# Even-layer mixer step: order of the ScalarE square, split of the first dense matmul stretches on TensorE, and unrolled ScalarE and VectorE step loops

A Trainium2 kernel in raw Bass, reviewed for correctness before it was run.

## The reference

~~~python
import math
import jax, jax.numpy as jnp
from jax import lax
import numpy as np
D_MODEL = 2048
BATCH = 1
SEQ = 256
DEPTH = 2
N_EVEN = (DEPTH + 1) // 2
N_ODD = DEPTH // 2
EPS = 1e-6
DA_WIDTH = D_MODEL // 2
DA_HEADS = 8
DA_HEAD_DIM = DA_WIDTH // DA_HEADS // 2
DA_V_DIM = 2 * DA_HEAD_DIM
ROPE_DIM = DA_HEAD_DIM // 4
ROPE_THETA = 500000.0
Q_BLOCK = 128
RW_WIDTH = D_MODEL // 2
RW_HEAD = 64
RW_HEADS = RW_WIDTH // RW_HEAD
DECAY_LORA = 64
AAA_LORA = 64
GATE_LORA = 32
RW_IN = 3 * RW_WIDTH + DECAY_LORA + AAA_LORA + GATE_LORA
RW_GN_EPS = 64e-5
EVEN_IN = 3 * DA_WIDTH + RW_IN
EVEN_OUT = DA_WIDTH + RW_WIDTH
HG_EXPAND = 128
HG_HEADS = D_MODEL // HG_EXPAND
HG_HEAD_DIM = D_MODEL // HG_HEADS
HG_CHUNK = 64
ODD_IN = 4 * D_MODEL
FFN_HIDDEN = -(-8 * D_MODEL // (3 * 256)) * 256
kernel_name = "hybrid_diffattn_rwkv7_hgrn2_swiglu"
def rms_norm(x, g, eps=EPS):
    xf = x.astype(jnp.float32)
    y = xf * lax.rsqrt(jnp.mean(xf * xf, axis=-1, keepdims=True) + eps)
    return (y * g).astype(x.dtype)
def partial_rope(x, cos, sin):
    half = ROPE_DIM // 2
    x1, x2, xp = x[..., :half], x[..., half:ROPE_DIM], x[..., ROPE_DIM:]
    return jnp.concatenate([x1 * cos - x2 * sin, x2 * cos + x1 * sin, xp], axis=-1).astype(x.dtype)
def diff_attention(qa, ka, va, lam_vec, subln_g, lam_init):
    B, S, _ = qa.shape
    pos = jnp.arange(S, dtype=jnp.float32)
    inv_freq = 1.0 / (ROPE_THETA ** (jnp.arange(0, ROPE_DIM, 2, dtype=jnp.float32) / ROPE_DIM))
    ang = pos[:, None] * inv_freq[None, :]
    cos = jnp.cos(ang)[:, None, None, :]
    sin = jnp.sin(ang)[:, None, None, :]
    q = partial_rope(qa.reshape(B, S, DA_HEADS, 2, DA_HEAD_DIM), cos, sin).transpose(0, 2, 3, 1, 4)
    k = partial_rope(ka.reshape(B, S, DA_HEADS, 2, DA_HEAD_DIM), cos, sin).transpose(0, 2, 3, 1, 4)
    v = va.reshape(B, S, DA_HEADS, DA_V_DIM).transpose(0, 2, 1, 3)
    lf = lam_vec.astype(jnp.float32)
    lam = jnp.exp(jnp.sum(lf[0] * lf[1])) - jnp.exp(jnp.sum(lf[2] * lf[3])) + lam_init
    scale = DA_HEAD_DIM ** -0.5
    outs = []
    for blk in range(S // Q_BLOCK):
        q0 = blk * Q_BLOCK
        kend = q0 + Q_BLOCK
        s = jnp.einsum('bhcqd,bhckd->bhcqk', q[:, :, :, q0:kend], k[:, :, :, :kend]).astype(jnp.float32) * scale
        mask = jnp.arange(kend)[None, :] <= (q0 + jnp.arange(Q_BLOCK))[:, None]
        p = jax.nn.softmax(jnp.where(mask, s, -jnp.inf), axis=-1)
        w = p[:, :, 0] - lam * p[:, :, 1]
        outs.append(jnp.einsum('bhqk,bhkv->bhqv', w.astype(v.dtype), v[:, :, :kend]))
    o = jnp.concatenate(outs, axis=2)
    o = rms_norm(o, subln_g) * (1.0 - lam_init)
    return o.transpose(0, 2, 1, 3).reshape(B, S, DA_WIDTH)
def rwkv7_time_mix(p, mu, w0, w_up, a0, a_up, g_up, k_k, k_a, r_k, ln_w, ln_b):
    B, S, _ = p.shape
    prev = jnp.pad(p, ((0, 0), (1, 0), (0, 0)))[:, :-1]
    xm = p + (prev - p) * mu
    c = [RW_WIDTH, 2 * RW_WIDTH, 3 * RW_WIDTH, 3 * RW_WIDTH + DECAY_LORA, 3 * RW_WIDTH + DECAY_LORA + AAA_LORA]
    r, k, v, wl, al, gl = jnp.split(xm, c, axis=-1)
    w_log = -jax.nn.softplus(-(w0 + jnp.tanh(wl) @ w_up)) - 0.5
    decay = jnp.exp(-jnp.exp(w_log.astype(jnp.float32)))
    a = jax.nn.sigmoid(a0 + al @ a_up)
    g = jax.nn.sigmoid(gl) @ g_up
    heads = lambda t: t.reshape(B, S, RW_HEADS, RW_HEAD)
    kk = heads(k * k_k).astype(jnp.float32)
    kk = kk / jnp.maximum(jnp.linalg.norm(kk, axis=-1, keepdims=True), 1e-12)
    k = k * (1.0 + (a - 1.0) * k_a)
    r_h, k_h, v_h, a_h, w_h = heads(r), heads(k), heads(v), heads(a), heads(decay)
    xs = tuple(t.astype(jnp.float32).transpose(1, 0, 2, 3) for t in (r_h, w_h, k_h, v_h, kk, a_h))
    def step(state, inp):
        rt, wt, kt, vt, kkt, at = inp
        sa = jnp.einsum('bhvk,bhk->bhv', state, -kkt)
        state = state * wt[:, :, None, :] + sa[..., None] * (kkt * at)[:, :, None, :] + vt[..., None] * kt[:, :, None, :]
        return state, jnp.einsum('bhvk,bhk->bhv', state, rt)
    init = jnp.zeros((B, RW_HEADS, RW_HEAD, RW_HEAD), jnp.float32)
    _, y = lax.scan(step, init, xs)
    y = y.transpose(1, 0, 2, 3)
    mean = jnp.mean(y, axis=-1, keepdims=True)
    var = jnp.mean(jnp.square(y - mean), axis=-1, keepdims=True)
    yn = ((y - mean) * lax.rsqrt(var + RW_GN_EPS)).reshape(B, S, RW_WIDTH) * ln_w + ln_b
    bonus = (jnp.sum(r_h * k_h * r_k, axis=-1, keepdims=True) * v_h).reshape(B, S, RW_WIDTH)
    return ((yn + bonus) * g).astype(p.dtype)
def hgrn2(p, lb, norm_g):
    B, S, _ = p.shape
    q, f, i, g = jnp.split(p, 4, axis=-1)
    f = lb + (1.0 - lb) * jax.nn.sigmoid(f.astype(jnp.float32))
    log_f = jnp.log(f)
    k = 1.0 - f
    n = S // HG_CHUNK
    chunks = lambda t: t.astype(jnp.float32).reshape(B, n, HG_CHUNK, HG_HEADS, -1).transpose(1, 0, 3, 2, 4)
    mask = jnp.tril(jnp.ones((HG_CHUNK, HG_CHUNK), bool))
    def step(state, inp):
        qc, kc, ic, lfc = inp
        b = jnp.cumsum(lfc, axis=-2)
        o_inter = jnp.einsum('bhtd,bhdv->bhtv', qc * jnp.exp(b), state)
        decay = jnp.exp(jnp.where(mask[:, :, None], b[:, :, :, None, :] - b[:, :, None, :, :], -jnp.inf))
        attn = jnp.einsum('bhtd,bhsd,bhtsd->bhts', qc, kc, decay)
        o = o_inter + jnp.einsum('bhts,bhsv->bhtv', attn, ic)
        b_last = b[:, :, -1:, :]
        state = jnp.exp(b_last[:, :, 0, :])[..., None] * state + jnp.einsum('bhsd,bhsv->bhdv', kc * jnp.exp(b_last - b), ic)
        return state, o
    init = jnp.zeros((B, HG_HEADS, HG_EXPAND, HG_HEAD_DIM), jnp.float32)
    _, o = lax.scan(step, init, (chunks(q), chunks(k), chunks(i), chunks(log_f)))
    o = o.transpose(1, 0, 3, 2, 4).reshape(B, S, HG_HEADS, HG_HEAD_DIM)
    o = rms_norm(o, norm_g).reshape(B, S, D_MODEL) * jax.nn.silu(g)
    return o.astype(p.dtype)
def setup_inputs(seed: int = 0) -> dict:
    key = jax.random.key(seed)
    ks = iter(list(jax.random.split(key, 32)))
    nrm = lambda shape, scale: jax.random.normal(next(ks), shape, jnp.float32) * scale
    gain = lambda shape: 1.0 + nrm(shape, 0.02)
    D = D_MODEL
    return {
        "x": nrm((BATCH, SEQ, D), 1.0),
        "attn_norm_g": gain((DEPTH, D)),
        "ffn_norm_g": gain((DEPTH, D)),
        "final_norm_g": gain((D,)),
        "even_w_in": nrm((N_EVEN, D, EVEN_IN), D ** -0.5),
        "even_w_out": nrm((N_EVEN, EVEN_OUT, D), EVEN_OUT ** -0.5),
        "da_lambda": nrm((N_EVEN, 4, DA_HEAD_DIM), 0.1),
        "da_subln_g": gain((N_EVEN, DA_V_DIM)),
        "rw_mu": jax.random.uniform(next(ks), (N_EVEN, RW_IN), jnp.float32),
        "rw_w0": jax.random.uniform(next(ks), (N_EVEN, RW_WIDTH), jnp.float32, minval=-6.5, maxval=-1.5),
        "rw_w_up": nrm((N_EVEN, DECAY_LORA, RW_WIDTH), 0.1 * DECAY_LORA ** -0.5),
        "rw_a0": nrm((N_EVEN, RW_WIDTH), 0.1),
        "rw_a_up": nrm((N_EVEN, AAA_LORA, RW_WIDTH), 0.5 * AAA_LORA ** -0.5),
        "rw_g_up": nrm((N_EVEN, GATE_LORA, RW_WIDTH), GATE_LORA ** -0.5),
        "rw_k_k": 0.85 + nrm((N_EVEN, RW_WIDTH), 0.02),
        "rw_k_a": gain((N_EVEN, RW_WIDTH)),
        "rw_r_k": nrm((N_EVEN, RW_HEADS, RW_HEAD), 0.1),
        "rw_ln_w": gain((N_EVEN, RW_WIDTH)),
        "rw_ln_b": nrm((N_EVEN, RW_WIDTH), 0.01),
        "odd_w_in": nrm((N_ODD, D, ODD_IN), D ** -0.5),
        "odd_w_out": nrm((N_ODD, D, D), D ** -0.5),
        "hg_lower_bound": nrm((DEPTH, D), 1.0),
        "hg_norm_g": gain((N_ODD, HG_HEAD_DIM)),
        "ffn_w_gate": nrm((DEPTH, D, FFN_HIDDEN), D ** -0.5),
        "ffn_w_up": nrm((DEPTH, D, FFN_HIDDEN), D ** -0.5),
        "ffn_w_down": nrm((DEPTH, FFN_HIDDEN, D), FFN_HIDDEN ** -0.5),
    }
def reference(x, attn_norm_g, ffn_norm_g, final_norm_g, even_w_in, even_w_out, da_lambda, da_subln_g,
              rw_mu, rw_w0, rw_w_up, rw_a0, rw_a_up, rw_g_up, rw_k_k, rw_k_a, rw_r_k, rw_ln_w, rw_ln_b,
              odd_w_in, odd_w_out, hg_lower_bound, hg_norm_g, ffn_w_gate, ffn_w_up, ffn_w_down):
    s_lb = jax.nn.softmax(hg_lower_bound.astype(jnp.float32), axis=0)
    lb_all = jnp.cumsum(s_lb, axis=0) - s_lb[0]
    for layer in range(DEPTH):
        j = layer // 2
        h = rms_norm(x, attn_norm_g[layer])
        if layer % 2 == 0:
            p = h @ even_w_in[j]
            qa, ka, va = jnp.split(p[..., :3 * DA_WIDTH], 3, axis=-1)
            lam_init = 0.8 - 0.6 * math.exp(-0.3 * layer)
            a_out = diff_attention(qa, ka, va, da_lambda[j], da_subln_g[j], lam_init)
            b_out = rwkv7_time_mix(p[..., 3 * DA_WIDTH:], rw_mu[j], rw_w0[j], rw_w_up[j], rw_a0[j], rw_a_up[j],
                                   rw_g_up[j], rw_k_k[j], rw_k_a[j], rw_r_k[j], rw_ln_w[j], rw_ln_b[j])
            mix = jnp.concatenate([a_out, b_out.astype(a_out.dtype)], axis=-1) @ even_w_out[j]
        else:
            p = h @ odd_w_in[j]
            mix = hgrn2(p, lb_all[layer], hg_norm_g[j]) @ odd_w_out[j]
        x = x + mix.astype(x.dtype)
        h = rms_norm(x, ffn_norm_g[layer])
        x = x + ((jax.nn.silu(h @ ffn_w_gate[layer]) * (h @ ffn_w_up[layer])) @ ffn_w_down[layer]).astype(x.dtype)
    return rms_norm(x, final_norm_g)
_drawn_inputs = setup_inputs
def setup_inputs(seed=0):
    import zlib
    import numpy as np
    out = dict(_drawn_inputs(seed))
    spreads = {}
    factors = {'ffn_norm_g': 2.744,
     'final_norm_g': 2.94,
     'da_subln_g': 3.776,
     'rw_w_up': 8.0,
     'rw_a0': 2.874,
     'rw_k_k': 7.378,
     'rw_k_a': 5.749,
     'rw_ln_w': 6.233,
     'rw_ln_b': 8.0,
     'hg_norm_g': 7.559}
    for name, (base, spread) in spreads.items():
        noise = np.random.default_rng([zlib.crc32(name.encode()), seed]).standard_normal(out[name].shape)
        drawn = base * np.exp(spread * noise) if base else spread * noise
        out[name] = __import__('jax').numpy.asarray(drawn.astype(out[name].dtype))
    for name, factor in factors.items():
        out[name] = (out[name] * factor).astype(out[name].dtype)
    return out
~~~

## The kernel before

This version passed the check below.

Parts that the change does not touch are left out, as marked.

~~~python
from contextlib import ExitStack
import math
import numpy as np
import concourse.bass as bass
from concourse import mybir
F32 = mybir.dt.float32
F32R = mybir.dt.float32r
ACT = mybir.ActivationFunctionType
ALU = mybir.AluOpType
AX = mybir.AxisListType
P = 128
D = 2048
T = 256
KT = D // P
NRW = 8
NHG = 16
FB = 44
PASSES = (16, 16, 12)
EPS = 1e-6
GN_EPS = 64e-5
RAW, RES = 4, 2
HALF = KT // 2
LEVELS = 7
LAM_INIT = 0.8 - 0.6 * math.exp(0.0)
NEG_EXP_HALF = -math.exp(-0.5)
LOG_SHIFT = 24
C_ONES, C_HEAD, C_ROT = 0, 128, 256
C_LVL = 384
C_ID = C_LVL + LEVELS * P
C_TRI = C_ID + P
C_COS = C_TRI + 2 * P
C_SIN = C_COS + T
C_CAUSAL = C_SIN + T
C_HALF = C_CAUSAL + 3 * P
C_LOW0 = C_HALF + 6 * 64
C_IDH = C_LOW0 + 64
C_END = C_IDH + 64
P_MU, P_W0, P_A0, P_KK, P_KA, P_RK = 0, 3, 4, 5, 6, 7
NPAR = 8
G_ATT0, G_FFN0, G_ATT1, G_FFN1, G_FIN = 0, 16, 32, 48, 64
G_LB0, G_LB1 = 80, 96
G_SUB, G_HGN, G_MUW, G_MUG = 112, 113, 114, 115
G_LAM = 116
NG = G_LAM + 256
# ... lines 45 to 79 left out
def build(nc, xT, w_even, w_even_out, w_odd, w_odd_out, w_gu, w_down, consts, gains, par, par_ln, wa_up, g_up, out):
    with ExitStack() as ctx:
        def sb(name, shape, dt=F32):
            return ctx.enter_context(nc.sbuf_tensor(name, shape, dt))
        def sem(name):
            return ctx.enter_context(nc.semaphore(name))
# ... lines 86 to 97 left out
        ARENA = 16273
# ... lines 99 to 122 left out
        AR = take(2, 2, P)
# ... lines 124 to 126 left out
        LTR = take(4, 2 * P)
        KTR = take(4, 2 * P)
        TT = take(4, 2, 64)
# ... lines 130 to 166 left out
        DD = take(8, T)
        XX = take(8, T)
        AM = take(6, T)
# ... lines 170 to 192 left out
        HALVES = (slice(0, 64), slice(64, P))
# ... lines 194 to 212 left out
        acc = [ctx.enter_context(nc.psum_tensor(f"acc{i}", [P, 512], F32)) for i in range(2)]
        pm = ctx.enter_context(nc.psum_tensor("mixer_banks", [P, 6 * 512], F32))
# ... lines 215 to 222 left out
        S = {}
# ... lines 224 to 243 left out
        class Block:
            def __init__(self, base, i=None, step=0, kt=KT, narrow=False):
                self.kt, self.narrow = kt, narrow
                self.n = base if i is None else base + step * i
# ... lines 248 to 313 left out
        EARLY = 6
        TAIL = (NRW - 1, KT - 1)
        FIRST = EARLY + 1
        ORDER = [f for r in range(KT - EARLY) for f in ((r, EARLY + r) if r < EARLY else (EARLY + r,))]
        LOWRANK = 0
        EVEN = 2
        EVEN_OUT = EVEN + 6 * NRW
        FFN = []
        n = EVEN_OUT + KT + 1
        for layer in range(2):
# ... lines 324 to 328 left out
            if layer == 0:
                ODD = n
                ODD_OUT = ODD + 4 * NHG
                n = ODD_OUT + KT
        TOTAL = n
        def even_block(j, i=None):
            return lambda u: Block(EVEN + 6 * j + 6 + u, i, 12, narrow=True)
        def evacuated(eng, n):
# ... lines 337 to 388 left out
        def _(pool):
            def scale(n, dst, done):
                evacuated(pool, n)
                pool.tensor_tensor(dst, dst, nrs, ALU.mult).then_inc(S[done], 1)
            def add_squares(m, rounds):
                pool.memset(nss, 0.0).then_inc(S["sq_sum"], 1)
                with pool.Fori(0, rounds) as i:
                    for u in range(4):
                        pool.wait_ge(S["sq"], m * KT + 4 * i + u + 1)
                        pool.wait_ge(S["sq_sum"], m * (KT + 1) + 4 * i + u + 1)
                        pool.tensor_tensor(nss, nss, nsq[:, u], ALU.add).then_inc(S["sq_sum"], 1)
            def even_step(j, more=True):
                pool.wait_ge(evac_done, 6 * j + 9)
                pool.wait_ge(S["at_end"], j + 1)
# ... lines 403 to 412 left out
            def ffn(layer):
                pool.wait_ge(S["norm_rstd"], 2 + 2 * layer)
                first = FB * layer
                for m, (gate_up, down) in zip(PASSES, FFN[layer]):
                    with pool.Fori(0, m // 2) as i:
                        for b in range(2):
                            scale(Block(gate_up + 2 * b, i, 4).n, gate32[:, b], "gate_scaled")
                            pool.wait_ge(S["hid_silu"], first + 2 * i + b + 1)
                            pool.tensor_tensor(sil[:, b], sil[:, b], nrs, ALU.mult).then_inc(S["hid_scaled"], 1)
# ... lines 422 to 424 left out
            pool.wait_ge(S["consts_in"], 16)
            even_step(0)
            with pool.Fori(0, 3) as i:
                for e in range(2):
                    even_step(1 + 2 * i + e)
            even_step(7, more=False)
            waits(pool, NRW + 1, "rw_end", "at_end")
            add_squares(1, KT // 4)
            ffn(0)
            pool.wait_ge(S["norm_rstd"], 3)
            for u in range(3):
                scale(ODD + u, (hf, hi, hg)[u], "hg_scaled")
            with pool.Fori(0, NHG - 1) as h:
                for u, dst in enumerate((hq, hf, hi, hg)):
                    scale(Block(ODD + 3 + u, h, 4).n, dst, "hg_scaled")
            scale(ODD + 4 * NHG - 1, hq, "hg_scaled")
            pool.wait_ge(S["hg_end"], NHG + 1)
            add_squares(3, KT // 4)
            ffn(1)
        @block.scalar
        def _(act):
            def norm(m):
                act.wait_ge(S["sq_total"], m + 1)
                act.activation(nrs, bank(0)[:, 0:T], ACT.Ln, bias=c_eps, scale=1.0 / D).then_inc(S["norm_ln"], 1)
                act.wait_ge(S["norm_ln"], m + 1)
                act.activation(nrs, nrs, ACT.Exp, scale=-0.5).then_inc(S["norm_rstd"], 1)
            def high_part(k, gain):
                act.activation(hh[:, k], x[:, k], ACT.Copy, scale=gain).then_inc(S["h_high"], 1)
            waits(act, 1, "credits")
            act.preload_act_table_set("natural_log_exp_and_others")
            act.dma_start(wa, wa_up[0]).then_inc(S["rw_par"], 16)
            act.dma_start(pj, par[0]).then_inc(S["rw_par"], 16)
            act.dma_start(gu[0:32], g_up[0]).then_inc(S["rw_late"], 16)
            act.dma_start(pln, par_ln[0]).then_inc(S["rw_late"], 16)
# ... lines 459 to 463 left out
                for k in range(4 * q, 4 * q + 4):
                    high_part(k, gn[:, G_ATT0 + k:G_ATT0 + k + 1])
            for half in range(2):
                Block(LOWRANK + 1).high(act, half)
            for q in range(4):
                act.activation(sq_all[:, 4 * q:4 * q + 4], x[:, 4 * q:4 * q + 4], ACT.Square).then_inc(S["sq"], 4)
            act.wait_ge(S["lam_dve"], 3)
            act.activation(lamt[:, 2:4], lamt[:, 0:2], ACT.Exp).then_inc(S["lam_act"], 1)
            for half in range(2):
                Block(LOWRANK + 2).high(act, half)
            norm(0)
            for half in range(2):
                Block(LOWRANK + 3).high(act, half)
            act.wait_ge(S["low_mixed"], 2)
            act.activation(thw[0:64], xm[0:64, 0], ACT.Tanh).then_inc(S["low_acts"], 1)
            act.activation(thw[64:128], xm[64:128, 0], ACT.Copy).then_inc(S["low_acts"], 1)
            act.activation(sgl[0:32], xm[0:32, 1], ACT.Sigmoid).then_inc(S["low_acts"], 1)
            act.wait_ge(S["lam_dve"], 1)
            act.activation(hlb, homl, ACT.Sigmoid).then_inc(S["lam_act"], 1)
            act.wait_ge(S["low_acts"], 3)
            def even_step(j, block, more=True):
                def high(half):
                    block(half // 2).high(act, half % 2)
                high(2)
                act.wait_ge(S["rw_za"], j + 1)
                act.activation(lw, bank(5)[:, 0:T], ACT.Sigmoid, bias=pj[:, P_W0:P_W0 + 1]).then_inc(S["rw_sig"], 1)
                act.activation(ag, bank(0)[:, 0:T], ACT.Sigmoid, bias=pj[:, P_A0:P_A0 + 1]).then_inc(S["rw_a"], 1)
                act.preload_act_table_set("natural_log_exp_and_others")
                high(3)
                act.wait_ge(S["rw_xv"], j + 1)
                act.activation(d3[:, 2], xm[:, 1], ACT.Square, scale=pj[:, P_KK:P_KK + 1]).then_inc(S["rw_sq"], 1)
                act.wait_ge(S["rw_b"], 2 * j + 2)
                act.wait_ge(S["rw_mid"], 2 * j + 2)
                for c in range(2):
                    act.activation(e1[:, c], b_sum[:, c], ACT.Exp, bias=nbm[:, c:c + 1]).then_inc(S["rw_e1"], 1)
                    act.activation(e2[:, c], b_sum[:, c, 1:], ACT.Exp, bias=pbm[:, c:c + 1], scale=-1.0).then_inc(S["rw_e2"], 1)
                act.activation(ebm, pbm[:, 1:2], ACT.Exp).then_inc(S["rw_ebm"], 1)
                high(4)
                act.wait_ge(S["rw_ssmax"], j + 1)
                act.activation(rn, d3[:, 2], ACT.Ln, scale=2.0 ** LOG_SHIFT).then_inc(S["rw_ssln"], 1)
                act.wait_ge(S["rw_ssln"], j + 1)
                act.activation(rn, rn, ACT.Exp, scale=-0.5, bias=c_shift).then_inc(S["rw_rn"], 1)
                act.wait_ge(S["rw_vt"], j + 1)
                act.activation(flat(Vn), bank(4)[:, 256:512], ACT.Copy).then_inc(S["rw_vn"], 1)
                high(5)
                if more:
                    waits(act, j + 1, "rw_rk", "rw_t1", "rw_kk", "rw_sq", "rw_a")
                    act.dma_start(wa, wa_up[j + 1]).then_inc(S["rw_par"], 16)
                    act.dma_start(pj, par[j + 1]).then_inc(S["rw_par"], 16)
                act.wait_ge(S["rw_LTR"], 2 * j + 2)
                for r in HALVES:
                    act.activation(Ld[r], LTR[r, :, r], ACT.Copy).then_inc(S["rw_L"], 1)
                high(6)
                high(7)
                def z_copy(l):
                    rows = slice(0, P) if l < LEVELS - 1 else HALVES[1]
                    act.wait_ge(S["rw_Z"], 6 * j + l)
                    act.activation(flat(Zs)[rows], bank(2)[rows, 0:256], ACT.Copy).then_inc(S["rw_Zs"], 1)
                z_copy(1)
                act.wait_ge(S["at_nb"], j + 1)
                for q, cols in enumerate((slice(0, P), slice(P, 3 * P))):
                    for c in range(2):
                        n = 2 * q + c
                        act.activation(prob[:, c, cols], prob[:, c, cols], ACT.Exp, bias=anb[:, n:n + 1], scale=0.125,
                                       accum_out=asum[:, n:n + 1]).then_inc(S["at_p"], 1)
                high(8)
# ... lines 530 to 539 left out
                for q in range(2):
                    act.activation(on[:, q], bank(3)[:, q * P:(q + 1) * P], ACT.Square, accum_out=ass[:, q:q + 1]).then_inc(S["at_ss"], 1)
                act.wait_ge(S["at_ss"], 2 * j + 2)
                act.activation(aln, ass, ACT.Ln, scale=1.0 / P, bias=c_eps).then_inc(S["at_ln"], 1)
                act.wait_ge(S["at_ln"], j + 1)
                act.activation(ars, aln, ACT.Exp, scale=-0.5, bias=c_ln08).then_inc(S["at_rs"], 1)
                high(11)
                z_copy(5)
# ... lines 548 to 551 left out
                act.wait_ge(S["rw_R0"], j + 1)
                act.activation(nR[:, 0], bank(5)[:, 256:384], ACT.Copy, scale=-1.0).then_inc(S["rw_nR0"], 1)
                act.wait_ge(S["rw_U0"], j + 1)
                act.activation(Us[:, 0], bank(5)[:, 384:512], ACT.Copy).then_inc(S["rw_Us0"], 1)
                act.wait_ge(S["rw_R1"], j + 1)
                act.activation(nR[:, 1], bank(1)[:, 0:P], ACT.Copy, scale=-1.0).then_inc(S["rw_nR1"], 1)
                act.wait_ge(S["rw_U1"], j + 1)
                act.activation(Us[:, 1], bank(2)[:, 0:P], ACT.Copy).then_inc(S["rw_Us1"], 1)
                high(13)
                act.wait_ge(S["rw_yc"], j + 1)
                act.activation(ysq, yc, ACT.Square).then_inc(S["rw_ysq"], 1)
                act.wait_ge(S["rw_yvar"], j + 1)
                act.activation(yrs, yvar, ACT.Ln, scale=1.0 / 64, bias=c_gn).then_inc(S["rw_yln"], 1)
                act.wait_ge(S["rw_yln"], j + 1)
                act.activation(yrs, yrs, ACT.Exp, scale=-0.5).then_inc(S["rw_yrs"], 1)
                act.preload_act_table_set("sigmoid_and_others")
                act.wait_ge(S["rw_yT"], j + 1)
                act.wait_ge(S["rw_late"], 32 * j + 32)
                act.activation(yT, bank(1)[:, 256:512], ACT.Identity, scale=pln[:, 0:1], bias=pln[:, 1:2]).then_inc(S["rw_yTs"], 1)
                if more:
                    waits(act, j + 1, "rw_yTs", "rw_g")
                    act.dma_start(gu[0:32], g_up[j + 1]).then_inc(S["rw_late"], 16)
                    act.dma_start(pln, par_ln[j + 1]).then_inc(S["rw_late"], 16)
            for u in range(5):
                for half in range(2):
                    Block(EVEN + u + 2).high(act, half)
            act.preload_act_table_set("sigmoid_and_others")
            even_step(0, even_block(0))
            with act.Fori(0, 3) as i:
                for e in range(2):
                    even_step(1 + 2 * i + e, even_block(1 + e, i))
            even_step(7, even_block(7), more=False)
            def square(base, norm=None, gain=None):
                at_end = base + KT == TOTAL
                if norm is None:
                    with act.Fori(0, KT // 4) as i:
                        for u in range(4):
                            for half in range(2):
                                Block(base + 2 + u, i, 4).high(act, half)
                    return
                act.preload_act_table_set("natural_log_exp_and_others")
                for k in range(KT):
                    for half in range(2 if base + k + 2 < TOTAL else 0):
                        Block(base + k + 2).high(act, half)
                    Block(base + k).wait_evacuated(act)
                    if gain is not None:
                        high_part(k, gn[:, gain + k:gain + k + 1])
                    act.wait_ge(S["sq_sum"], norm * (KT + 1) + k - 2)
                    act.activation(nsq[:, k % 4], x[:, k], ACT.Square).then_inc(S["sq"], 1)
            def ffn(layer, gain):
                norm(1 + 2 * layer)
                first = 0
                for m, (gate_up, down) in zip(PASSES, FFN[layer]):
                    with act.Fori(0, m // 2) as i:
                        for b in range(2):
                            for half in range(2):
                                Block(gate_up + 2 * b + 2, i, 4).high(act, half)
                            act.wait_ge(S["gate_scaled"], FB * layer + first + 2 * i + b + 1)
                            act.activation(sil[:, b], gate32[:, b], ACT.Silu).then_inc(S["hid_silu"], 1)
# ... lines 611 to 618 left out
            for at, f in enumerate(ORDER):
# ... lines 620 to 627 left out
                act.wait_ge(S["sq_sum"], KT + 1 + at - 2)
                act.activation(nsq[:, at % 4], x[:, f], ACT.Square).then_inc(S["sq"], 1)
            ffn(0, G_ATT1)
            norm(2)
            def gates():
                act.activation(fs, hf, ACT.Sigmoid).then_inc(S["hg_sig"], 1)
                act.activation(gsig, hg, ACT.Sigmoid).then_inc(S["hg_sig"], 1)
            def odd_step(h, last=False):
                blocks = [Block(ODD + 4 + u, h, 4) for u in range(5)]
                act.preload_act_table_set("natural_log_exp_and_others")
                act.wait_ge(S["hg_par"], 2 * h + 2)
                act.wait_ge(S["hg_sig"], 2 * h + 1)
                act.activation(lf, fs, ACT.Ln, scale=hpar[:, 1:2], bias=hpar[:, 0:1]).then_inc(S["hg_lf"], 1)
                blocks[1].high(act, 0)
                act.wait_ge(S["hg_iT"], h + 1)
                act.activation(flat(In), bank(5)[:, 0:256], ACT.Copy).then_inc(S["hg_In"], 1)
                blocks[1].high(act, 1)
                act.wait_ge(S["hg_D"], 13 * h + 7)
                act.activation(DD[:, 7], DD[:, 0], ACT.Exp, scale=-1.0).then_inc(S["hg_E"], 1)
                act.wait_ge(S["hg_E"], 3 * h + 1)
                act.activation(DD[:, 0:4], DD[:, 0:4], ACT.Exp).then_inc(S["hg_E"], 1)
# ... lines 649 to 658 left out
                for q in range(2):
                    act.activation(hon[:, q], bank(5)[:, 256 + q * P:256 + (q + 1) * P], ACT.Square,
                                   accum_out=ass[:, q:q + 1]).then_inc(S["hg_ss"], 1)
                act.wait_ge(S["hg_ss"], 2 * h + 2)
                act.activation(aln, ass, ACT.Ln, scale=1.0 / P, bias=c_eps).then_inc(S["hg_ln"], 1)
                act.wait_ge(S["hg_ln"], h + 1)
                act.activation(ars, aln, ACT.Exp, scale=-0.5).then_inc(S["hg_rs"], 1)
                if not last:
                    blocks[4].high(act, 1)
# ... lines 668 to 683 left out
        def _(dve):
# ... lines 685 to 722 left out
            for n in range(2):
# ... lines 724 to 727 left out
                dve.wait_ge(evac_done, n + 3)
                dve.tensor_tensor(d3[:, n], r3[:, n, 0:T], r3[:, n, 1:], ALU.subtract).then_inc(S["dve_once"], 1)
                dve.wait_ge(S["dve_once"], n + 3)
                dve.scalar_tensor_tensor(xm[:, n], d3[:, n], gn[:, G_MUW + n:G_MUW + n + 1], r3[:, n, 1:],
                                         ALU.mult, ALU.add).then_inc(S["low_mixed"], 1)
                Block(LOWRANK + n + 2).low(dve, 1)
            def residual(this, k, count):
# ... lines 735 to 737 left out
                dve.tensor_tensor(x[:, k], x[:, k], b, ALU.add).then_inc(evac_done, 1)
            def even_step(j, block, more=True):
                def low(half):
                    block(half // 2).low(dve, half % 2)
                def evacuate(u):
# ... lines 743 to 745 left out
                    if 0 <= u < 3:
                        dve.wait_ge(S["rw_xv"], j + 1)
                    elif u in (3, 4):
                        dve.wait_ge(S["at_rot"], j + 1)
# ... lines 750 to 753 left out
                dve.wait_ge(S["rw_par"], 32 * j + 32)
                dve.tensor_scalar(omka, pj[:, P_KA:P_KA + 1], -1.0, 1.0, ALU.mult, ALU.add).then_inc(S["rw_prep"], 1)
                dve.tensor_tensor(d3, r3[:, :, 0:T], r3[:, :, 1:], ALU.subtract).then_inc(S["rw_prep"], 1)
                dve.wait_ge(S["rw_prep"], 9 * j + 2)
                for c, name in ((1, "rw_xk"), (0, "rw_xr"), (2, "rw_xv")):
# ... lines 759 to 761 left out
                dve.tensor_scalar(lw, lw, NEG_EXP_HALF, None, ALU.mult).then_inc(S["rw_prep"], 1)
                waits(dve, j + 1, "rw_xk", "rw_xr", "rw_xv")
                dve.tensor_scalar(d3[:, 1], xm[:, 1], pj[:, P_KK:P_KK + 1], None, ALU.mult).then_inc(S["rw_kk"], 1)
                dve.wait_ge(S["rw_prep"], 9 * j + 3)
                for c in range(2):
# ... lines 767 to 771 left out
                low(2)
                waits(dve, j + 1, "rw_ss", "rw_sq")
                dve.tensor_scalar(d3[:, 2], bank(2)[:, 0:T], 1e-24, None, ALU.max).then_inc(S["rw_ssmax"], 1)
                dve.wait_ge(S["rw_a"], j + 1)
                dve.wait_ge(S["rw_prep"], 9 * j + 1)
                dve.tensor_scalar(d3[:, 0], ag, pj[:, P_KA:P_KA + 1], omka, ALU.mult, ALU.add).then_inc(S["rw_t1"], 1)
                dve.wait_ge(S["rw_t1"], j + 1)
                dve.tensor_tensor(d3[:, 0], d3[:, 0], xm[:, 1], ALU.mult).then_inc(S["rw_prep"], 1)
                dve.wait_ge(S["rw_prep"], 9 * j + 4)
                dve.scalar_tensor_tensor(rkb, xm[:, 0], pj[:, P_RK:P_RK + 1], d3[:, 0], ALU.mult, ALU.mult).then_inc(S["rw_rk"], 1)
                evacuate(-1)
                low(3)
                dve.wait_ge(S["rw_e2"], 2 * j + 2)
                dve.tensor_tensor(bk[:, 1], d3[:, 0], flat(e2), ALU.mult).then_inc(S["rw_kt"], 1)
                dve.wait_ge(S["rw_e1"], 2 * j + 2)
                dve.tensor_tensor(AR[:, :, 1], xm[:, 0].rearrange("p (c t) -> p c t", c=2), e1[:, :, 1:], ALU.mult).then_inc(S["rw_rt"], 1)
                waits(dve, j + 1, "rw_rn", "rw_kk")
                dve.tensor_tensor(otmp, rn, rn, ALU.mult).then_inc(S["rw_prep"], 1)
                dve.wait_ge(S["rw_prep"], 9 * j + 5)
                dve.scalar_tensor_tensor(otmp, otmp, -0.5, d3[:, 2], ALU.mult, ALU.mult).then_inc(S["rw_prep"], 1)
                dve.wait_ge(S["rw_prep"], 9 * j + 6)
                dve.scalar_tensor_tensor(otmp, otmp, 1.5, rn, ALU.add, ALU.mult).then_inc(S["rw_prep"], 1)
                dve.wait_ge(S["rw_prep"], 9 * j + 7)
                dve.tensor_tensor(d3[:, 1], d3[:, 1], otmp, ALU.mult).then_inc(S["rw_prep"], 1)
                dve.wait_ge(S["rw_prep"], 9 * j + 8)
                dve.tensor_tensor(AR[:, :, 0], d3[:, 1].rearrange("p (c t) -> p c t", c=2), e1[:, :, 0:P], ALU.mult).then_inc(S["rw_at"], 1)
                dve.tensor_tensor(d3[:, 2], d3[:, 1], ag, ALU.mult).then_inc(S["rw_prep"], 1)
                dve.wait_ge(S["rw_prep"], 9 * j + 9)
                dve.tensor_tensor(bk[:, 0], d3[:, 2], flat(e2), ALU.mult).then_inc(S["rw_bt"], 1)
                low(4)
                dve.wait_ge(S["rw_ebm"], j + 1)
# ... lines 803 to 883 left out
                dve.wait_ge(S["rw_ymean"], 2 * j + 1)
                dve.tensor_scalar(ymean, ymean, 1.0 / 64, None, ALU.mult).then_inc(S["rw_ymean"], 1)
                dve.wait_ge(S["rw_ymean"], 2 * j + 2)
                dve.tensor_tensor(yc, y4, ymean.unsqueeze(2).broadcast_to([P, 4, 64]), ALU.subtract).then_inc(S["rw_yc"], 1)
                dve.wait_ge(S["rw_bonus"], j + 1)
                dve.tensor_tensor(rkb, bank(0)[:, 0:T], xm[:, 2], ALU.mult).then_inc(S["rw_bv"], 1)
                dve.wait_ge(S["rw_ysq"], j + 1)
                dve.reduce_sum(yvar, ysq, AX.X).then_inc(S["rw_yvar"], 1)
                waits(dve, j + 1, "rw_yrs", "rw_yc")
                dve.tensor_tensor(yc, yc, yrs.unsqueeze(2).broadcast_to([P, 4, 64]), ALU.mult).then_inc(S["rw_yn"], 1)
                evacuate(4)
                low(13)
                waits(dve, j + 1, "rw_yTs", "rw_bv")
                dve.tensor_tensor(yT, yT, rkb, ALU.add).then_inc(S["rw_sum"], 1)
                waits(dve, j + 1, "rw_sum", "rw_g")
                dve.tensor_tensor(otmp, yT, bank(1)[:, 0:T], ALU.mult).then_inc(S["rw_out"], 1)
                dve.wait_ge(S["rw_out"], 2 * j + 1)
                dve.tensor_scalar(mh[:, NRW + j], otmp, 1.0, None, ALU.mult).then_inc(S["rw_out"], 1)
                dve.wait_ge(S["rw_out"], 2 * j + 2)
                dve.tensor_tensor(ml[:, NRW + j], otmp, mh[:, NRW + j].bitcast(F32), ALU.subtract).then_inc(S["rw_end"], 1)
            dve.wait_ge(S["lam_act"], 2)
            dve.tensor_scalar(homl, hlb, -1.0, 1.0, ALU.mult, ALU.add)
            dve.wait_ge(S["consts_in"], 16)
            for u in range(5):
                Block(EVEN + u + 2).low(dve, 0)
                Block(EVEN + u, narrow=True).evacuate(dve, even_dst[u])
                Block(EVEN + u + 2).low(dve, 1)
            even_step(0, even_block(0))
            with dve.Fori(0, 3) as i:
                for e in range(2):
                    even_step(1 + 2 * i + e, even_block(1 + e, i))
            even_step(7, even_block(7), more=False)
            added = [KT]
            def square(base, kt=KT, norm=None, gain=None):
                def one(k, u, this, ahead):
                    if ahead is not None:
                        ahead.low(dve, 0)
                    residual(this, k, k + 1 + first)
                    if ahead is not None:
                        ahead.low(dve, 1)
                    if gain is not None:
                        dve.wait_ge(S["h_high"], norm * KT + k + 1)
                        low_part(k, gn[:, gain + k:gain + k + 1] if isinstance(k, int) else gn[:, bass.ds(k + gain, 1)])
                first = added[0]
                added[0] += KT
                at_end = base + KT == TOTAL
                with dve.Fori(0, KT // 4 - at_end) as i:
                    for u in range(4):
                        one(4 * i + u, u, Block(base + u, i, 4, kt=kt), Block(base + 2 + u, i, 4))
                for n in range(TOTAL - 4, TOTAL if at_end else 0):
                    one(n - base, n % 4, Block(n, kt=kt), Block(n + 2) if n + 2 < TOTAL else None)
            def ffn(layer, gain):
                first = FB * layer
                for m, (gate_up, down) in zip(PASSES, FFN[layer]):
                    with dve.Fori(0, m // 2) as i:
                        for b in range(2):
                            n = first + 2 * i + b
                            up = Block(gate_up + 2 * b + 1, i, 4)
                            Block(gate_up + 2 * b + 2, i, 4).low(dve, 0)
# ... lines 943 to 980 left out
            dve.wait_ge(S["dve_once"], 6)
            def odd_step(h, last=False):
                def low(half):
                    if half < 4 or not last:
# ... lines 985 to 1068 left out
            dve.wait_ge(S["hg_par"], 2)
            with dve.Fori(0, NHG - 1) as h:
                odd_step(h)
            odd_step(NHG - 1, last=True)
# ... lines 1073 to 1078 left out
        def _(pe):
            def norm(m):
                first = (LOWRANK, FFN[0][0][0], ODD, FFN[1][0][0], None)[m]
                if m < 4:
                    for k in range(KT):
                        pe.wait_ge(S["h_low"], m * KT + (ORDER.index(k) if m == 1 else k) + 1)
                        Block(first, narrow=m == 0).tile(pe, k, hs)
# ... lines 1086 to 1092 left out
            pe.sem_inc(half_done, 2 * RES)
            pe.sem_inc(evac_done, 2)
            pe.wait_ge(S["credits"], 1)
            norm(0)
            for n in range(LOWRANK + 2, EVEN + 6):
                for half in range(2):
                    Block(n, narrow=True).products(pe, half, hs)
            def even_step(j, block, more=True):
                done = [0]
                def dense(n):
                    for part in range(done[0] // HALF, (done[0] + n - 1) // HALF + 1):
                        ks = range(max(done[0], part * HALF) % KT, (min(done[0] + n, part * HALF + HALF) - 1) % KT + 1)
                        b = block(part * HALF // KT)
                        if more:
                            b.run(pe, ks, hs)
                        elif ks[0] < KT - 2:
                            Block(b.n, kt=KT - 2).run(pe, range(ks[0], min(ks[-1] + 1, KT - 2)), ms, [k for k in range(KT) if k not in TAIL])
                    done[0] += n
                if not isinstance(j, int) or j > 0:
                    pe.wait_ge(S["rw_bv"], j)
                pe.wait_ge(S["at_end"], j + 1)
                pe.wait_ge(S["low_acts"], 3)
                pe.wait_ge(S["rw_par"], 32 * j + 32)
                pe.matmul(bank(5)[:, 0:T], wa[0:64], thw[0:64], start=True, stop=True)
                pe.matmul(bank(0)[:, 0:T], wa[64:128], thw[64:128], start=True, stop=True).then_inc(S["rw_za"], 1)
                pe.wait_ge(evac_done, 6 * j + 9)
                pe.matmul(bank(3), rot, flat(aqk), start=True, stop=True).then_inc(S["at_rot"], 1)
                dense(8)
                pe.wait_ge(S["rw_sq"], j + 1)
                pe.matmul(bank(2)[:, 0:T], head_ones, d3[:, 2], start=True, stop=True).then_inc(S["rw_ss"], 1)
                pe.wait_ge(S["rw_xv"], j + 1)
                for c in range(2):
                    last = transposed(bank(4)[:, 256 + c * P:256 + (c + 1) * P], xm[:, 2, c * P:(c + 1) * P])
                last.then_inc(S["rw_vt"], 1)
                dense(24)
                waits(pe, j + 1, "rw_at", "rw_bt", "rw_rt", "rw_kt", "rw_sig", "rw_a")
                hc = [(h, c) for h in range(2) for c in range(2)]
                for n, (h, c) in enumerate(hc):
                    rows, cols = slice(64 * h, 64 * h + 64), slice(c * P, (c + 1) * P)
                    last = pe.matmul(bank(n // 2)[:, (n % 2) * 256:(n % 2) * 256 + 256], bk[rows, 0, cols],
                                     AR[rows, c].rearrange("p a b -> p (a b)"), start=True, stop=True)
                last.then_inc(S["rw_m1"], 1)
                pe.wait_ge(S["rw_vn"], j + 1)
                for b in range(2):
                    for c in range(2):
                        for h in range(2):
                            rows, at = HALVES[h], slice(c * P + 64 * b, c * P + 64 * b + 64)
                            last = pe.matmul(bank(4 + h)[HALVES[b], 64 * c:64 * c + 64], AR[rows, c, 0, HALVES[b]], bk[rows, 0, at], start=True, stop=True)
                last.then_inc(S["rw_m3"], 1)
                waits(pe, j + 1, "at_sin", "rw_ssmax")
                for n, (h, c) in enumerate(hc):
                    rows, cols = slice(64 * h, 64 * h + 64), slice(c * P, (c + 1) * P)
                    last = pe.matmul(bank(2 + n // 2)[:, (n % 2) * 256:(n % 2) * 256 + 256], bk[rows, 1, cols],
                                     AR[rows, c].rearrange("p a b -> p (a b)"), start=True, stop=True)
                last.then_inc(S["rw_m2"], 1)
                dense(3)
                pe.wait_ge(S["rw_T0"], 3 * j + 2)
                waits(pe, j + 1, "at_qk")
                for c in range(2):
                    rows = slice(64 * c, 64 * c + 64)
                    pe.matmul(bank(4 + c)[:, 0:P], qk[rows, 0, 0:P], qk[rows, 1, 0:P], start=True, stop=True)
                    last = pe.matmul(bank(4 + c)[:, P:3 * P], qk[rows, 0, P:T], qk[rows, 1], start=True, stop=True)
# ... lines 1155 to 1169 left out
                def txt(l):
# ... lines 1171 to 1182 left out
                    last.then_inc(S["rw_TXT"], 1)
                dense(3)
                z(1)
                dense(3)
                txt(1)
                dense(4)
                z(2)
                dense(3)
                pe.wait_ge(S["at_sm"], 2 * j + 2)
                pe.wait_ge(evac_done, 6 * j + 10)
# ... lines 1193 to 1199 left out
                last.then_inc(S["at_wT"], 1)
                dense(4)
                z(3)
                dense(3)
                txt(3)
                waits(pe, j + 1, "at_wt", "at_vn")
                pe.matmul(bank(3)[:, 0:P], wt[:, 0:P], avn[:, 0], start=True, stop=True)
                pe.matmul(bank(3)[:, P:2 * P], wt[:, P:2 * P], avn[:, 0], start=True, stop=False)
                pe.matmul(bank(3)[:, P:2 * P], wt[:, 2 * P:3 * P], avn[:, 1], start=False, stop=True).then_inc(S["at_o"], 1)
                dense(4)
                z(4)
                dense(3)
                txt(4)
                pe.wait_ge(S["at_on"], j + 1)
# ... lines 1214 to 1238 left out
                pe.matmul(bank(1)[:, P:2 * P], kbn[:, 0], Vn[:, 0], start=True, stop=False)
                pe.matmul(bank(1)[:, P:2 * P], kbn[:, 1], Us[:, 0], start=False, stop=True).then_inc(S["rw_S"], 1)
                for h in range(2):
                    o, v = bank(2)[:, 256 + 64 * h:320 + 64 * h], slice(64 * h, 64 * h + 64)
# ... lines 1243 to 1287 left out
            def ffn(layer):
                norm(1 + 2 * layer)
                first = FB * layer
                for m, (gate_up, down) in zip(PASSES, FFN[layer]):
# ... lines 1292 to 1302 left out
                    run(down + 4, KT // 4 - 1, ms, kt=m)
            waits(pe, NRW + 1, "rw_end", "at_end")
            tail = Block(EVEN_OUT + EARLY, kt=2 * EARLY)
            for half in range(2):
# ... lines 1307 to 1322 left out
            def odd_step(h, last=False):
                def dense(first, end):
                    for part in range(first // HALF, 0 if last else (end - 1) // HALF + 1):
                        ks = range(max(first, part * HALF) % KT, (min(end, part * HALF + HALF) - 1) % KT + 1)
                        Block(ODD + 4 + part * HALF // KT, h, 4).run(pe, ks, hs)
                def out_tiles(b, ks, incs):
                    for k in ks if last else ():
                        Block(ODD_OUT + b).tile(pe, k, ms, incs)
# ... lines 1331 to 1349 left out
                pe.matmul(bank(5)[:, 384:512], A01, In[:, 0], start=True, stop=False)
                pe.matmul(bank(5)[:, 384:512], AM[:, 0, P:T], In[:, 1], start=False, stop=True).then_inc(S["hg_o"], 1)
                dense(46, 54)
                pe.wait_ge(S["hg_on"], h + 1)
# ... lines 1354 to 1364 left out
            Block(ODD_OUT).tile(pe, KT - 1, ms, (1, 2))
            Block(ODD_OUT + 1).tile(pe, KT - 1, ms, (0, 1))
# ... lines 1367 to 1370 left out
def kernel(x, attn_norm_g, ffn_norm_g, final_norm_g, even_w_in, even_w_out, da_lambda, da_subln_g, rw_mu, rw_w0,
# ... lines 1372 to 1416 left out
    aps = {k: nc.dram_tensor(k, v.shape, F32, kind="ExternalInput").ap() for k, v in arrays.items()}
    out = nc.dram_tensor("out", (P, KT, T), F32, kind="ExternalOutput").ap()
# ... lines 1419 to 1422 left out
~~~

## The change

The change reschedules the head of each even-layer mixer step. ScalarE computes the squared keys (`rw_sq`) right after the two sigmoids, before the table-set switch and the next weight split, so the chain behind `rw_ss` can start sooner. TensorE runs a whole dense block (16 tiles) before the norm matmul instead of half a block, and the following stretch shrinks from 24 to 16 tiles so the total stays the same. The ScalarE and VectorE loops over the eight steps become plain Python loops, which removes loop branches and register arithmetic.

~~~diff
--- before.py
+++ after.py
@@ -487,12 +487,12 @@
                 high(2)
                 act.wait_ge(S["rw_za"], j + 1)
                 act.activation(lw, bank(5)[:, 0:T], ACT.Sigmoid, bias=pj[:, P_W0:P_W0 + 1]).then_inc(S["rw_sig"], 1)
                 act.activation(ag, bank(0)[:, 0:T], ACT.Sigmoid, bias=pj[:, P_A0:P_A0 + 1]).then_inc(S["rw_a"], 1)
+                act.wait_ge(S["rw_xv"], j + 1)
+                act.activation(d3[:, 2], xm[:, 1], ACT.Square, scale=pj[:, P_KK:P_KK + 1]).then_inc(S["rw_sq"], 1)
                 act.preload_act_table_set("natural_log_exp_and_others")
                 high(3)
-                act.wait_ge(S["rw_xv"], j + 1)
-                act.activation(d3[:, 2], xm[:, 1], ACT.Square, scale=pj[:, P_KK:P_KK + 1]).then_inc(S["rw_sq"], 1)
                 act.wait_ge(S["rw_b"], 2 * j + 2)
                 act.wait_ge(S["rw_mid"], 2 * j + 2)
                 for c in range(2):
                     act.activation(e1[:, c], b_sum[:, c], ACT.Exp, bias=nbm[:, c:c + 1]).then_inc(S["rw_e1"], 1)
@@ -575,13 +575,10 @@
             for u in range(5):
                 for half in range(2):
                     Block(EVEN + u + 2).high(act, half)
             act.preload_act_table_set("sigmoid_and_others")
-            even_step(0, even_block(0))
-            with act.Fori(0, 3) as i:
-                for e in range(2):
-                    even_step(1 + 2 * i + e, even_block(1 + e, i))
-            even_step(7, even_block(7), more=False)
+            for j in range(NRW):
+                even_step(j, even_block(j), more=j < NRW - 1)
             def square(base, norm=None, gain=None):
                 at_end = base + KT == TOTAL
                 if norm is None:
                     with act.Fori(0, KT // 4) as i:
@@ -907,13 +904,10 @@
             for u in range(5):
                 Block(EVEN + u + 2).low(dve, 0)
                 Block(EVEN + u, narrow=True).evacuate(dve, even_dst[u])
                 Block(EVEN + u + 2).low(dve, 1)
-            even_step(0, even_block(0))
-            with dve.Fori(0, 3) as i:
-                for e in range(2):
-                    even_step(1 + 2 * i + e, even_block(1 + e, i))
-            even_step(7, even_block(7), more=False)
+            for j in range(NRW):
+                even_step(j, even_block(j), more=j < NRW - 1)
             added = [KT]
             def square(base, kt=KT, norm=None, gain=None):
                 def one(k, u, this, ahead):
                     if ahead is not None:
@@ -1116,16 +1110,16 @@
                 pe.matmul(bank(5)[:, 0:T], wa[0:64], thw[0:64], start=True, stop=True)
                 pe.matmul(bank(0)[:, 0:T], wa[64:128], thw[64:128], start=True, stop=True).then_inc(S["rw_za"], 1)
                 pe.wait_ge(evac_done, 6 * j + 9)
                 pe.matmul(bank(3), rot, flat(aqk), start=True, stop=True).then_inc(S["at_rot"], 1)
-                dense(8)
+                dense(16)
                 pe.wait_ge(S["rw_sq"], j + 1)
                 pe.matmul(bank(2)[:, 0:T], head_ones, d3[:, 2], start=True, stop=True).then_inc(S["rw_ss"], 1)
                 pe.wait_ge(S["rw_xv"], j + 1)
                 for c in range(2):
                     last = transposed(bank(4)[:, 256 + c * P:256 + (c + 1) * P], xm[:, 2, c * P:(c + 1) * P])
                 last.then_inc(S["rw_vt"], 1)
-                dense(24)
+                dense(16)
                 waits(pe, j + 1, "rw_at", "rw_bt", "rw_rt", "rw_kt", "rw_sig", "rw_a")
                 hc = [(h, c) for h in range(2) for c in range(2)]
                 for n, (h, c) in enumerate(hc):
                     rows, cols = slice(64 * h, 64 * h + 64), slice(c * P, (c + 1) * P)
~~~

## The check

The check is the build for the chip, then a run in the instruction-level simulator with its race detector on. The run must end, and the outputs must be finite and agree with the reference within bounds. The ways it can end:

A. it passes
B. a data race: two accesses to the same memory (SBUF, PSUM or DRAM) that nothing orders, a PSUM bank conflict among them
C. a semaphore race: a wait that different increments can meet, or an increment or clear that is not ordered with a wait and can change what the wait sees
D. deadlock or hang: instructions wait on each other for ever, whether the build finds the cycle, the simulator stops, or the run times out
E. NaN or inf turns up in an output or on the way
F. wrong values: finite, but they differ from the reference by more than the check allows
G. a read of memory that was never written or still holds another tile's data, or an access out of bounds
H. the build refuses the kernel: no space, an operand or instruction that the hardware rules do not allow, or a check of the builder such as low-precision accumulation
I. the chip stops the program with an error

## The review, before the run

**Unrolled loops.** The old code ran steps 0, then 1 to 6 in a `Fori`, then 7 with `more=False`. The new `for j in range(NRW)` gives the same sequence, with `more=j < NRW - 1`. `even_block(j)` with `i=None` was already used for steps 0 and 7. The loop's block stride of 12 is a multiple of `RAW` = 4 and `RES` = 2, so slot choices agree. Waits such as `9 * j + 9` take the same values. Safe.

**Square moved up on ScalarE.**
- It still waits for `rw_xv >= j + 1`. VectorE issues `rw_xk`, `rw_xr`, `rw_xv` in that order, so `xm[:, 1]` is ready and `d3[:, 2]` has had its last read.
- VectorE reaches `rw_xv` before any `low(...)` of the step. It therefore does not need `high(3)`, and no cycle forms.
- `high(3)` is next needed by `low(3)` and by the second dense stretch, both later.
- Square now runs under the sigmoid table set. It is a cheap function, likely present there, and a load would otherwise be inserted. Small risk.

**Dense split, steps 0 to 6.** `dense(16)` covers both halves of `block(0)`. Those were split by `high(12)`, `high(13)`, `low(12)`, `low(13)` of the previous step, or by the prologue. The accumulator was freed by `evacuate(4)`, which `evac_done >= 6 * j + 9` covers. The moving operand is `hs`, fixed for these steps. The sum 16 + 16 equals 8 + 24, and the order of halves is unchanged. The mixer banks are separate from `acc`. Safe.

**Dense split, step 7.** This place deserves the least trust. With `more=False` the dense work is no longer an input projection. The blocks are `EVEN + 48 + u`, which is `EVEN_OUT + u`, and the moving operand is `ms`, the mixer output in `mh` and `ml`.

The tile list is `[k for k in range(KT) if k not in TAIL]` with `TAIL = (7, 15)`, giving 0..6 and 8..14. Positions 0 to 7 are k = 0..6 and 8. Positions 8 to 13 are k = 9..14.

Tile 14 is `NRW + 6`, the recurrent output of step 6. VectorE writes it in the last two instructions of that step: `mh[:, NRW + j]` (second `rw_out`) and `ml[:, NRW + j]` (`rw_end`).

Before the change, `dense(8)` read only k = 0..6 and 8. PE then waited for `rw_sq >= 8`. That increment follows `rw_xv` of step 7, which VectorE issues after `rw_end` of step 6. This transitive chain appears to have protected tile 14.

Now `dense(16)` reads positions 8 to 13 before that wait. The PE waits that remain ahead of it at j = 7 are:
- `rw_bv >= 7`: raised in step 6 before the normalisation, well before `rw_out`.
- `at_end >= 8`: the attention half only, which covers tile 6.
- `low_acts`: raised by ScalarE before step 0; and `rw_par >= 256`: loads issued in the middle of step 6.
- `evac_done >= 51`: block 48, that is `evacuate(4)` of step 6. VectorE runs it before `low(13)`, `rw_sum`, `rw_out` and `rw_end`.
- The weight half itself: ready at `low(13)`, also before `rw_sum`.

None of these comes after `rw_end` of step 6. The explicit `waits(pe, NRW + 1, "rw_end", "at_end")` comes only after step 7. The omitted end of the PE step could hide a wait on `rw_end`, but the separate `rw_bv` wait at the head would then be redundant.

So TensorE's read and VectorE's write of `mh[:, 14]` and `ml[:, 14]` are unordered.

**Symptom.** VectorE needs roughly four 256-column operations after `low(13)`. TensorE has most of two dense halves to run before position 13. The values may well arrive in time, so finite correct numbers are plausible in the simulated timing. The race detector should still object to the missing order.

**Chances.** A 0.15, B 0.72, C 0.02, D 0.03, E 0.02, F 0.03, G 0.02, H 0.01, I 0.00.

Forecast: B.

## The result

The version failed with a data race.

~~~text
RaceCondition: Single-core race (core 0)
READ(mix_split) without proper synchronization with prior op WRITE(mix_split) which is DVE instruction #656, but this READ is only synchronized with DVE instructions through #652.
Prior Instruction I-5647 : DVE TensorScalarPtr wait:S[rw_out]>=13 out=[dt.float32r@mix_split_set+7168:[[8192, 128], [1, 256]]] in=[dt.float32@arena_set+11143:[[16273, 128], [1, 256]], 1] op0=AluOpType.mult reverse0=False op1=AluOpType.bypass reverse1=False apply_transpose=False is_tensor_scalar_addr=False is_scalar_tensor_tensor=False is_tensor_tensor_scan=False negate_second_output=False  update:S[rw_out]++1
Current Instruction I-12502 :  PE Matmult out=[dt.float32@acc0_set:[[512, 128], [1, 512]]] in=[dt.float32r@mix_split_set+7168:[[8192, 128], [1, 512]], dt.float32r@w_high_set+1664:[[4096, 128], [1, 128]]] start_tensor_calc=False stop_tensor_calc=True tile_size=(128, 128) tile_position=(0, 0) 
~~~

## The repair

A later version passed the same check. Against the failing version:

~~~diff
--- before.py
+++ after.py
@@ -1094,18 +1094,20 @@
             def even_step(j, block, more=True):
                 done = [0]
                 def dense(n):
                     for part in range(done[0] // HALF, (done[0] + n - 1) // HALF + 1):
                         ks = range(max(done[0], part * HALF) % KT, (min(done[0] + n, part * HALF + HALF) - 1) % KT + 1)
                         b = block(part * HALF // KT)
                         if more:
                             b.run(pe, ks, hs)
                         elif ks[0] < KT - 2:
+                            if ks[0] >= HALF:
+                                pe.wait_ge(S["rw_end"], NRW)
                             Block(b.n, kt=KT - 2).run(pe, range(ks[0], min(ks[-1] + 1, KT - 2)), ms, [k for k in range(KT) if k not in TAIL])
                     done[0] += n
                 if not isinstance(j, int) or j > 0:
                     pe.wait_ge(S["rw_bv"], j)
                 pe.wait_ge(S["at_end"], j + 1)
                 pe.wait_ge(S["low_acts"], 3)
                 pe.wait_ge(S["rw_par"], 32 * j + 32)
                 pe.matmul(bank(5)[:, 0:T], wa[0:64], thw[0:64], start=True, stop=True)
                 pe.matmul(bank(0)[:, 0:T], wa[64:128], thw[64:128], start=True, stop=True).then_inc(S["rw_za"], 1)
~~~

## Why

**The fault.** In step 7 (`more=False`) the dense stretches multiply `ms`, the mixer output, by the output-projection weights. The tile list is `[k for k in range(KT) if k not in TAIL]`. `TAIL` is (7, 15), so position 7 holds tile 8, positions 8 to 12 hold tiles 9 to 13, and position 13 holds tile 14. Tile 14 is `NRW + 6`, which VectorE writes at the end of step 6 in `mh[:, NRW + j]` and `ml[:, NRW + j]`.

Before the change, `dense(8)` stopped at position 7, and `pe.wait_ge(S["rw_sq"], j + 1)` stood ahead of position 8. At j = 7 that wait needs ScalarE's square of step 7. The square waits for `rw_xv >= 8`, and VectorE issues that increment after the end of step 6. The wait for the squared keys therefore also ordered tile 14.

`dense(16)` has two parts, `ks` = 0..7 and 8..15, the second cut to 8..13. Position 13 now runs before the `rw_sq` wait. None of the waits shown ahead of it covers the end of step 6. `rw_bv >= 7` and `evac_done >= 51` are both reached earlier in that step, and `at_end >= 8` concerns the attention half.

**The message fits.**
- The writer waits for `S[rw_out]>=13`. With `2 * j + 1` that gives j = 6, the `mh` line.
- Its offset 7168 is 14 × 512. The read takes 512 columns from the same offset, so high and low parts of a tile lie side by side.
- The weight offset 1664 is 13 × 128, which is position 13.
- The read is ordered through VectorE instruction #652, and the write is #656. The `yT` add, the `otmp` multiply and the `mh` write stand in a row after `low(13)`. A last wait on that weight half would leave a gap of about this size. Exactly which instruction is #652 is not settled, because the bodies of `low` and `run` and the numbering of waits are not shown.

The `ml` write comes later still and was unordered as well. The tool named the `mh` write.

**The repair.** The two added lines are `if ks[0] >= HALF:` and `pe.wait_ge(S["rw_end"], NRW)`. `rw_end` is raised by the `ml` write, which itself waits for `rw_out >= 14`, so it covers both halves of tile 14.

The value 8 must mean that step 6 is done. The wait for `NRW + 1` after eight steps implies one initial increment, in lines left out. Were 8 to need step 7, TensorE would stand at this wait before issuing `rw_ss` of step 7. VectorE needs `rw_ss` on its way to step 7's `rw_end`, so the kernel would hang. The repaired version passed.

The condition spares positions 0 to 7, whose newest recurrent tile is 8. Later odd halves repeat the wait, which is already met by then. This is a true producer-to-consumer wait, so it cures the fault and does not merely silence the check.

**Lines not involved.** The unrolled ScalarE and VectorE loops and the earlier square stay in the repaired version. Step 7 stood outside the loops before as well. The square still raises `rw_sq` after `rw_xv`. The other steps read `hs`, not `ms`. The 16/16 split stays too and is sound with the wait. Going back to 8/24 while keeping the other changes should also restore the order (not run).

**Not settled.** Whether the simulated values would have been wrong is not shown, because the detector stopped the run.

## On a chip

The hazard is real on a chip: the Trainium skill, "Trainium Architecture — The Big Picture", says that engines run in parallel and synchronise only through semaphores, so TensorE could read tile 14 before VectorE has written its high or low part and put silently wrong sums into one output block of the even layer. Whether it would lose that race is not shown.

## The review in hindsight

The review named the fault, the tile and the letter. What decided it was following `dense` into its `more=False` branch, seeing that the operand changes from `hs` to `ms`, and mapping positions through `TAIL` to find tile 14 at position 13. It then listed the TensorE waits shown ahead of that read at j = 7 and placed each against `rw_end` of step 6. The tool's offsets 7168 and 1664 and its `S[rw_out]>=13` agree with that count.

## What to carry to other kernels

When work moves ahead of a wait, list everything that wait ordered through other engines, not only the buffer its name suggests. Here `rw_sq` also kept the recurrent output of step 6 ahead of its reader in step 7. Check the special last trip on its own, because the same call may read another operand there. A wait on the producer's own end semaphore, placed right before the read, does not depend on where unrelated work stands; check that its count stands for the last write the read needs.
